# A change to a kernel

A Trainium2 kernel in Tile for eight cores. Each change is traced through the code before it is run; then its result is given, and at the end why.

## The inputs

From the reference program:

~~~python
D_MODEL = 1024
BATCH = 1
SEQ = 1024
DEPTH = 1
N_MIXERS = 3
N_RET = (DEPTH + 2) // N_MIXERS
N_GDN = (DEPTH + 1) // N_MIXERS
N_SSD = DEPTH // N_MIXERS
D_FF = 4 * D_MODEL
NORM_EPS = 1e-6
CONV_K = 4
RET_HEADS = 4
RET_DK = D_MODEL // RET_HEADS
RET_DV = 2 * D_MODEL // RET_HEADS
RET_QK = RET_HEADS * RET_DK
RET_V = RET_HEADS * RET_DV
RET_IN = 2 * RET_QK + 2 * RET_V
RET_CHUNK = 128
RET_ROPE_BASE = 10000.0
GDN_QK_HEADS = 8
GDN_V_HEADS = 16
GDN_DK = 128
GDN_DV = 128
GDN_QK = GDN_QK_HEADS * GDN_DK
GDN_V = GDN_V_HEADS * GDN_DV
GDN_CONV_CH = 2 * GDN_QK + GDN_V
GDN_IN = GDN_CONV_CH + GDN_V + 2 * GDN_V_HEADS
GDN_CHUNK = 64
SSD_D_INNER = 2 * D_MODEL
SSD_HEAD_DIM = 64
SSD_HEADS = SSD_D_INNER // SSD_HEAD_DIM
SSD_GROUPS = 8
SSD_STATE = 128
SSD_CONV_CH = SSD_D_INNER + 2 * SSD_GROUPS * SSD_STATE
SSD_IN = SSD_D_INNER + SSD_CONV_CH + SSD_HEADS
SSD_CHUNK = 128
kernel_name = 'hybrid_ret_gdn_ssd_adaln_trunk'
_drawn_inputs = setup_float32
def setup_float32(seed: int = 0) -> dict:
    key = jax.random.key(0)
    ks = jax.random.split(key, 26)
    def nrm(i, shape, scale):
        return jax.random.normal(ks[i], shape, jnp.float32) * scale
    return {
        'x': nrm(0, (BATCH, SEQ, D_MODEL), 1.0),
        'c': nrm(1, (BATCH, D_MODEL), 1.0),
        'ada_w': nrm(2, (DEPTH, D_MODEL, 6 * D_MODEL), 0.1 * D_MODEL ** -0.5),
        'ada_b': nrm(3, (DEPTH, 6 * D_MODEL), 0.01),
        'norm_mix_g': 1.0 + nrm(4, (DEPTH, D_MODEL), 0.02),
        'norm_mlp_g': 1.0 + nrm(5, (DEPTH, D_MODEL), 0.02),
        'mlp_w1': nrm(6, (DEPTH, D_MODEL, D_FF), D_MODEL ** -0.5),
        'mlp_w2': nrm(7, (DEPTH, D_FF, D_MODEL), D_FF ** -0.5),
        'final_norm_g': 1.0 + nrm(8, (D_MODEL,), 0.02),
        'ret_w_in': nrm(9, (N_RET, D_MODEL, RET_IN), D_MODEL ** -0.5),
        'ret_w_out': nrm(10, (N_RET, RET_V, D_MODEL), RET_V ** -0.5),
        'gdn_w_in': nrm(11, (N_GDN, D_MODEL, GDN_IN), D_MODEL ** -0.5),
        'gdn_conv_w': nrm(12, (N_GDN, CONV_K, GDN_CONV_CH), CONV_K ** -0.5),
        'gdn_A_log': jnp.log(jax.random.uniform(ks[13], (N_GDN, GDN_V_HEADS), jnp.float32, 1.0, 16.0)),
        'gdn_dt_bias': _dt_bias(ks[14], (N_GDN, GDN_V_HEADS)),
        'gdn_norm_g': 1.0 + nrm(15, (N_GDN, GDN_DV), 0.02),
        'gdn_w_out': nrm(16, (N_GDN, GDN_V, D_MODEL), GDN_V ** -0.5),
        'ssd_w_in': nrm(17, (N_SSD, D_MODEL, SSD_IN), D_MODEL ** -0.5),
        'ssd_conv_w': nrm(18, (N_SSD, CONV_K, SSD_CONV_CH), CONV_K ** -0.5),
        'ssd_conv_b': nrm(19, (N_SSD, SSD_CONV_CH), 0.01),
        'ssd_A_log': jnp.log(jax.random.uniform(ks[20], (N_SSD, SSD_HEADS), jnp.float32, 1.0, 16.0)),
        'ssd_dt_bias': _dt_bias(ks[21], (N_SSD, SSD_HEADS)),
        'ssd_D': 1.0 + nrm(22, (N_SSD, SSD_HEADS), 0.1),
        'ssd_norm_g': 1.0 + nrm(23, (N_SSD, SSD_D_INNER), 0.02),
        'ssd_w_out': nrm(24, (N_SSD, SSD_D_INNER, D_MODEL), SSD_D_INNER ** -0.5),
    }
def setup_float32(seed=0):
    import zlib
    import numpy as np
    out = dict(_drawn_inputs(seed))
    spreads = {}
    factors = {'norm_mlp_g': 3.246, 'final_norm_g': 2.986}
    for name, (base, spread) in spreads.items():
        noise = np.random.default_rng([zlib.crc32(name.encode()), seed]).standard_normal(out[name].shape)
        drawn = base * np.exp(spread * noise) if base else spread * noise
        out[name] = __import__('jax').numpy.asarray(drawn.astype(out[name].dtype))
    for name, factor in factors.items():
        out[name] = (out[name] * factor).astype(out[name].dtype)
    return out
def setup_inputs():
    return {k: jnp.asarray(v).astype(jnp.bfloat16) for k, v in setup_float32(0).items()}
~~~

## The kernel

This version passes the check below. Lines that stand in the diff are not repeated here, as marked.

~~~python
# ... lines 1 to 11 stand in the diff
NH = 4
DK = 256
DV = 512
FF = 4096
EPS = 1e-6
P = 128
def input_shard_spec():
    return {}
def _tables():
# ... lines 21 to 28 stand in the diff
    dec = dec.reshape(NH, 8, P).transpose(0, 2, 1)
# ... lines 30 to 42 stand in the diff
    t_id = nc.inline_tensor(np.eye(P, dtype=np.float32).astype(bf), "t_id")
    out = outs[0].rearrange("o s d -> (o s) d") if len(outs[0].shape) == 3 else outs[0]
    x = ins["x"][0]
    ada_w = ins["ada_w"][0].rearrange("(k p) n -> p k n", p=P)
    w_in = ins["ret_w_in"][0].rearrange("(k p) n -> p k n", p=P)
# ... lines 48 to 66 stand in the diff
        epsc = per.tile([P, NH], F32, name="epsc")
        msk = per.tile([P, P], F32, name="msk")
        recv0 = per.tile([P, 8, P], BF16, name="recv0")
        recv1 = per.tile([P, 8, 65], F32, name="recv1")
        recv1b = recv1[:].rearrange("p s f -> p (s f)").bitcast(BF16).rearrange("p (s f) -> p s f", s=8)
        vecT = per.tile([P, 72], F32, name="vecT")
        cond = per.tile([P, 8], BF16, name="cond")
        mod1 = per.tile([P, 2], F32, name="mod1")
        mod1a = per.tile([P, 8, 2], F32, name="mod1a")
        mod2 = per.tile([P, 4], F32, name="mod2")
        mod2a = per.tile([P, 8, 4], F32, name="mod2a")
        g1c = per.tile([P, 8], F32, name="g1c")
        s1c = per.tile([P, 8], F32, name="s1c")
        g2c = per.tile([P, 8], F32, name="g2c")
# ... lines 81 to 144 stand in the diff
        nc.scalar.activation(cond[:], vecT[:, 0:8], ACT.Silu)
        def matvec(dst, w, ncols):
            pm = bank()
            for j in range(ncols):
                for k in range(8):
                    nc.tensor.matmul(
                        pm[:, j : j + 1], lhsT=w[:, k, j * P : (j + 1) * P], rhs=cond[:, k : k + 1],
# ... lines 152 to 239 stand in the diff
        nc.vector.tensor_add(out=g2c[:], in0=m2[:, 16:24], in1=vecT[:, 40:48])
        nc.vector.tensor_add(out=gtb[:, 8:16], in0=m2[:, 24:32], in1=vecT[:, 48:56])
# ... lines 242 to 249 stand in the diff
                for k in range(4):
                    nc.tensor.matmul(
# ... lines 252 to 422 stand in the diff
~~~

## The check

Each version is built for the chip and then run in the instruction-level simulator with its race detector on. The run must end, and the outputs must be finite and agree with the reference within bounds. A version can fail by a data race, a semaphore race, a deadlock, NaN or inf, wrong values, a read of memory that it has not written, or a refusal by the build. The simulator fills memory that was never written with NaN and refuses most reads of bytes that still belong to an earlier tile. Tile gives a tile its slot at its first write; tiles of one tag take their slots in the order in which the code first writes them, while other ready work may be reordered; a deadlock over slots is found when the kernel is built.

## Change 1, to the kernel above

~~~diff
--- before.py
+++ after.py
@@ -1,11 +1,15 @@
+from contextlib import ExitStack
+import ml_dtypes
 import numpy as np
 import concourse.bass as bass
 import concourse.tile as tile
 from concourse import mybir
+from concourse.libnrt import get_dma_mask_from_physical
 F32 = mybir.dt.float32
 BF16 = mybir.dt.bfloat16
 ACT = mybir.ActivationFunctionType
 ALU = mybir.AluOpType
+ENG = mybir.EngineType
 GROUPS = [list(range(8))]
 D = 1024
 S = 1024
@@ -21,8 +25,7 @@
     pos = np.arange(S, dtype=np.float32)
     inv = np.float32(10000.0) ** (-np.linspace(0.0, 1.0, DK // 2, dtype=np.float32))
     ang = pos[None, :] * inv[:, None]
-    cos = np.cos(ang).astype(np.float32)
-    sin = np.sin(ang).astype(np.float32)
+    cs = np.stack([np.cos(ang), np.sin(ang)], 1).astype(np.float32)
     lg = np.log1p(-np.exp2(-5.0 - np.arange(NH))).astype(np.float64)
     s = np.arange(S, dtype=np.float64)
     dec = np.exp((512.0 - s)[None, :] * lg[:, None]) * (DK ** -0.5)
@@ -30,13 +33,12 @@
     epst = EPS * np.exp(2.0 * (512.0 - s)[None, :] * lg[:, None])
     epst = epst.reshape(NH, 8, P).transpose(1, 2, 0)
     mask = (np.arange(P)[None, :] >= np.arange(P)[:, None]).astype(np.float32)
-    return cos, sin, np.ascontiguousarray(dec, np.float32), np.ascontiguousarray(epst, np.float32), mask
+    return cs, np.ascontiguousarray(dec, np.float32), np.ascontiguousarray(epst, np.float32), mask
 def kernel(tc, ins, outs):
     nc = tc.nc
-    import ml_dtypes
     bf = ml_dtypes.bfloat16
-    cos, sin, dec, epst, mask = _tables()
-    t_cs = nc.inline_tensor(np.stack([cos, sin], 1).astype(bf), "t_cs")
+    cs_np, dec, epst, mask = _tables()
+    t_cs = nc.inline_tensor(cs_np.astype(bf), "t_cs")
     t_dec = nc.inline_tensor(dec, "t_dec")
     t_eps = nc.inline_tensor(epst, "t_eps")
     t_mask = nc.inline_tensor(mask, "t_mask")
@@ -48,19 +50,16 @@
     w_out = ins["ret_w_out"][0].rearrange("(k p) n -> p k n", p=P)
     w1 = ins["mlp_w1"][0].rearrange("(k p) n -> p k n", p=P)
     w2 = ins["mlp_w2"][0].rearrange("(k p) n -> p k n", p=P)
-    pid = nc.sync.partition_id()
-    pair = pid // 2
-    from contextlib import ExitStack
     with ExitStack() as es:
+        es.enter_context(tc.manual_schedule(engines={ENG.PE, ENG.Activation, ENG.DVE, ENG.Pool, ENG.SP}))
         per = es.enter_context(tc.sbuf_pool(name="per", bufs=1))
+        wp = es.enter_context(tc.sbuf_pool(name="wp", bufs=1))
         ps = es.enter_context(tc.psum_pool(name="ps", bufs=8))
         def bank(dt=F32):
             return ps.tile([P, 512 if dt == F32 else 1024], dt, name="bk", tag="bk")
         stg = per.tile([72, P], BF16, name="stg")
         ident = per.tile([P, P], BF16, name="ident")
-        wp = es.enter_context(tc.sbuf_pool(name="wp", bufs=1))
-        wo_sb = wp.tile([P, 16, D], BF16, name="wo_sb", offset=0)
-        w1_sb = per.tile([P, 8, FF], BF16, name="w1_sb")
+        w1_sb = [per.tile([P, 8, 512], BF16, name=f"w1_{f}") for f in range(8)]
         xmy = per.tile([P, D], BF16, name="xmy")
         fng = per.tile([P, D], BF16, name="fng")
         dcol = per.tile([P, 8], F32, name="dcol")
@@ -81,64 +80,76 @@
         s2c = per.tile([P, 8], F32, name="s2c")
         gtb = per.tile([P, 16], F32, name="gtb")
         gt1 = per.tile([P, D], F32, name="gt1")
-        gt2 = per.tile([P, D], F32, name="gt2")
         ssx = per.tile([P, 8], F32, name="ssx")
         rx = per.tile([P, 8], F32, name="rx")
         mhalf = per.tile([P, NH], F32, name="mhalf")
         ones = per.tile([P, 1], BF16, name="ones")
+        wo_sb = [wp.tile([P, 4, D], BF16, name=f"wo_{i}", offset=i * 8192) for i in range(4)]
         early = ExitStack()
         ea = early.enter_context(tc.sbuf_pool(name="ea", bufs=1))
-        tmp = early.enter_context(tc.sbuf_pool(name="tmp", bufs=2))
-        ap_ = early.enter_context(tc.sbuf_pool(name="ap_", bufs=1))
-        ada1 = ap_.tile([P, 8, 256], BF16, name="ada1", offset=0)
-        ada2 = ap_.tile([P, 8, 512], BF16, name="ada2", offset=4096)
-        xq = early.enter_context(tc.sbuf_pool(name="xq", bufs=1))
-        xs = xq.tile([P, 8, D], BF16, name="xs", offset=0)
+        tmp = early.enter_context(tc.sbuf_pool(name="tmp", bufs=1))
+        r1 = early.enter_context(tc.sbuf_pool(name="r1", bufs=1))
+        r2 = early.enter_context(tc.sbuf_pool(name="r2", bufs=1))
         hT = ea.tile([P, 8, S], BF16, name="hT")
-        wq = ea.tile([P, 8, DK], BF16, name="wq")
-        wk = xq.tile([P, 8, DK], BF16, name="wk", offset=16384)
+        wx = ea.tile([P, 8, DK], BF16, name="wx")
         wv = ea.tile([P, 8, 256], BF16, name="wv")
         wg = ea.tile([P, 8, 256], BF16, name="wg")
         cs = ea.tile([P, 2, S], BF16, name="cs")
-        qT = xq.tile([P, 2, S], BF16, name="qT", offset=0)
-        kT = xq.tile([P, 2, S], BF16, name="kT", offset=4096)
-        vN = xq.tile([P, 8, 256], BF16, name="vN", offset=8192)
-        gT = xq.tile([P, 2, S], BF16, name="gT", offset=12288)
-        pT = ap_.tile([P, 8, S], BF16, name="pT", offset=0)
-        send0 = ea.tile([P, 8, P], BF16, name="send0")
-        send1 = ea.tile([P, 8, 65], F32, name="send1")
+        xr_ = [ea.tile([P, 2, 512], BF16, name=f"xr{h}") for h in range(2)]
+        qk = [ea.tile([P, 2, 2, 512], BF16, name=f"qk{h}") for h in range(2)]
+        vN = ea.tile([P, 8, 256], BF16, name="vN")
+        gT = ea.tile([P, 2, S], BF16, name="gT")
+        xs = r1.tile([P, 8, D], BF16, name="xs", offset=0)
+        pT = r1.tile([P, 8, S], BF16, name="pT", offset=0)
+        ada1 = r2.tile([P, 8, 256], BF16, name="ada1", offset=0)
+        ada2 = r2.tile([P, 8, 512], BF16, name="ada2", offset=4096)
+        o2 = r2.tile([P, 2, S], BF16, name="o2", offset=0)
+        send0 = r2.tile([P, 8, P], BF16, name="send0", offset=4096)
+        send1 = r2.tile([P, 8, 65], F32, name="send1", offset=6144)
         send1b = send1[:].rearrange("p s f -> p (s f)").bitcast(BF16).rearrange("p (s f) -> p s f", s=8)
-        o2 = xq.tile([P, 2, S], BF16, name="o2", offset=16384)
+        loads = []
+        def load(o, i, depth=2):
+            ld = nc.sync.dma_start(out=o, in_=i)
+            if depth and len(loads) >= depth:
+                tc.add_manual_dep(
+                    ld.ins, loads[-depth].ins.name,
+                    mybir.DependencyInfo(mybir.DependencyClass.Sync, mybir.DependencyReason.DATA), reason="pace",
+                )
+            loads.append(ld)
+            return ld
         row = lambda ap: ap[tuple(slice(None) for _ in ap.shape)].flatten().rearrange("(r f) -> r f", f=P)
         nc.scalar.dma_start(out=stg[0:8, :], in_=row(ins["c"]))
         nc.scalar.dma_start(out=stg[8:56, :], in_=row(ins["ada_b"]))
         nc.scalar.dma_start(out=stg[56:64, :], in_=row(ins["norm_mix_g"]))
         nc.scalar.dma_start(out=stg[64:72, :], in_=row(ins["norm_mlp_g"]))
         nc.scalar.dma_start(out=ident[:], in_=t_id[:, :])
-        nc.sync.dma_start(out=ada1[:], in_=ada_w[:, :, bass.ds(pid * 256, 256)])
-        xr = x.rearrange("(b p) d -> p b d", p=P)
-        for b in range(0, 8, 2):
-            nc.sync.dma_start(out=xs[:, b : b + 2, :], in_=xr[:, b : b + 2, :])
-        nc.sync.dma_start(out=wq[:], in_=w_in[:, :, bass.ds(pair * 256, 256)])
-        nc.sync.dma_start(out=wk[:], in_=w_in[:, :, bass.ds(pair * 256 + 1024, 256)])
-        nc.sync.dma_start(out=cs[:], in_=t_cs[:, :, :])
-        nc.sync.dma_start(out=wv[:], in_=w_in[:, :, bass.ds(pid * 256 + 2048, 256)])
-        nc.sync.dma_start(out=wg[:], in_=w_in[:, :, bass.ds(pid * 256 + 4096, 256)])
-        nc.sync.dma_start(out=dcol[:], in_=t_dec[bass.ds(pair, 1), :, :].rearrange("o p j -> (o p) j"))
-        nc.sync.dma_start(out=epsc[:], in_=t_eps[bass.ds(pid, 1), :, :].rearrange("o p j -> (o p) j"))
-        nc.sync.dma_start(out=msk[:], in_=t_mask[:, :])
-        nc.sync.dma_start(out=ada2[:], in_=ada_w[:, :, bass.ds(pid * 512 + 2048, 512)])
-        nc.sync.dma_start(out=xmy[:], in_=x[bass.ds(pid * P, P), :])
-        nc.sync.dma_start(out=fng[:], in_=ins["final_norm_g"][:].partition_broadcast(P))
-        for k in range(0, 16, 4):
-            nc.sync.dma_start(out=wo_sb[:, k : k + 4, :], in_=w_out[:, k : k + 4, :])
-        for n in range(0, 8):
-            nc.sync.dma_start(out=w1_sb[:, :, n * 512 : (n + 1) * 512], in_=w1[:, :, n * 512 : (n + 1) * 512])
+        pid = nc.sync.partition_id()
+        pair = pid // 2
+        xrw = x.rearrange("(b p) d -> p b d", p=P)
+        load(ada1[:], ada_w[:, :, bass.ds(pid * 256, 256)])
+        load(xs[:, 0:2, :], xrw[:, 0:2, :])
+        load(xs[:, 2:4, :], xrw[:, 2:4, :])
+        load(wx[:], w_in[:, :, bass.ds((pid % 2) * 1024 + pair * 256, 256)])
+        load(xs[:, 4:6, :], xrw[:, 4:6, :])
+        load(wv[:], w_in[:, :, bass.ds(pid * 256 + 2048, 256)])
+        load(xs[:, 6:8, :], xrw[:, 6:8, :])
+        load(cs[:], t_cs[:, :, :])
+        load(wg[:], w_in[:, :, bass.ds(pid * 256 + 4096, 256)])
+        load(dcol[:], t_dec[bass.ds(pair, 1), :, :].rearrange("o p j -> (o p) j"))
+        load(epsc[:], t_eps[bass.ds(pid, 1), :, :].rearrange("o p j -> (o p) j"))
+        load(msk[:], t_mask[:, :])
+        load(ada2[:], ada_w[:, :, bass.ds(pid * 512 + 2048, 512)])
+        load(xmy[:], x[bass.ds(pid * P, P), :])
+        load(fng[:], ins["final_norm_g"][:].partition_broadcast(P))
+        for i in range(4):
+            load(wo_sb[i][:], w_out[:, i * 4 : i * 4 + 4, :])
+        for f in range(8):
+            load(w1_sb[f][:], w1[:, :, f * 512 : (f + 1) * 512])
         nc.vector.memset(ones[:], 1.0)
         nc.vector.memset(mhalf[:], -0.5)
-        def rsq(dst, src, eps):
+        def rsq(dst, src, eps, n):
             nc.gpsimd.tensor_scalar(out=dst, in0=src, scalar1=eps, scalar2=None, op0=ALU.add)
-            nc.gpsimd.tensor_tensor(out=dst, in0=dst, in1=mhalf[:, 0:1], op=ALU.pow)
+            nc.gpsimd.tensor_tensor(out=dst, in0=dst, in1=mhalf[:, 0:n], op=ALU.pow)
         pv = bank(BF16)
         nc.tensor.transpose(pv[:, 0:72], stg[:, :], ident[0:72, 0:72])
         nc.vector.tensor_copy(out=vecT[:], in_=pv[:, 0:72])
@@ -152,88 +163,199 @@
                         start=(k == 0), stop=(k == 7),
                     )
             nc.vector.tensor_copy(out=dst[:], in_=pm[:, 0:ncols])
-        def allgather(dst, src):
-            with tc.collective(replica_groups=GROUPS, shared_outs=[dst[:]], sems=1) as cc:
-                inc = cc.remote_dma_broadcast_einops(dst[:], src[:], remote_sem=cc.sems[0], repeat="R p f -> S p R f")
-                cc.wait_inc(cc.sems[0], inc, acquire=[dst[:]])
+        coll = ExitStack()
+        cc = coll.enter_context(
+            tc.collective(
+                replica_groups=GROUPS, sems=6,
+                shared_outs=[mod1a[:], mod2a[:], qk[0][:], qk[1][:], recv0[:], recv1[:]],
+            )
+        )
+        def allgather(i, dst, src):
+            inc = cc.remote_dma_broadcast_einops(dst[:], src[:], remote_sem=cc.sems[i], repeat="R p f -> S p R f")
+            cc.wait_inc(cc.sems[i], inc, acquire=[dst[:]])
         matvec(mod1, ada1, 2)
-        allgather(mod1a, mod1)
+        allgather(0, mod1a, mod1)
+        tb = {}
+        def xnorm(i):
+            hf = i // 2
+            for b in (2 * i, 2 * i + 1):
+                jk = tmp.tile([P, D], BF16, name="jk", tag=f"jk{b % 2}")
+                if b % 2 == 0:
+                    nc.scalar.activation(jk[:], xs[:, b, :], ACT.Square, accum_out=ssx[:, b : b + 1])
+                else:
+                    nc.vector.scalar_tensor_tensor(
+                        out=jk[:], in0=xs[:, b, :], scalar=1.0, in1=xs[:, b, :], op0=ALU.mult, op1=ALU.mult,
+                        accum_out=ssx[:, b : b + 1],
+                    )
+            rsq(rx[:, 2 * i : 2 * i + 2], ssx[:, 2 * i : 2 * i + 2], D * EPS, 2)
+            for b in (2 * i, 2 * i + 1):
+                nc.vector.tensor_scalar(
+                    out=xs[:, b, :], in0=xs[:, b, :], scalar1=rx[:, b : b + 1], scalar2=D ** 0.5,
+                    op0=ALU.mult, op1=ALU.mult,
+                )
+        def xtrans(i):
+            hf = i // 2
+            if i % 2 == 0:
+                tb[hf] = [bank(BF16) for _ in range(4)]
+            for k in range(8):
+                for b in (2 * i, 2 * i + 1):
+                    c0 = (k % 2) * 512 + (b % 4) * P
+                    nc.tensor.transpose(tb[hf][k // 2][:, c0 : c0 + P], xs[:, b, k * P : (k + 1) * P], ident[:])
+        def xevac(hf):
+            for k in range(8):
+                src = tb[hf][k // 2][:, (k % 2) * 512 : (k % 2 + 1) * 512]
+                dst = hT[:, k, hf * 512 : (hf + 1) * 512]
+                if k % 2 == 0:
+                    nc.vector.tensor_scalar(
+                        out=dst, in0=src, scalar1=g1c[:, k : k + 1], scalar2=s1c[:, k : k + 1],
+                        op0=ALU.mult, op1=ALU.add,
+                    )
+                else:
+                    nc.scalar.activation(dst, src, ACT.Identity, bias=s1c[:, k : k + 1], scale=g1c[:, k : k + 1])
+        def proj_x(hf):
+            ts = slice(hf * 512, (hf + 1) * 512)
+            eo = []
+            for par in range(2):
+                pq = bank()
+                for k in range(8):
+                    nc.tensor.matmul(pq[:], lhsT=wx[:, k, par::2], rhs=hT[:, k, ts], start=(k == 0), stop=(k == 7))
+                e = tmp.tile([P, 512], BF16, name=f"eo{par}", tag=f"eo{par}")
+                nc.scalar.copy(e[:], pq[:])
+                eo.append(e)
+            return eo
+        def rope(hf, eo):
+            ts = slice(hf * 512, (hf + 1) * 512)
+            e, o = eo
+            t1 = tmp.tile([P, 512], BF16, name="t1", tag="t1")
+            t2 = tmp.tile([P, 512], BF16, name="t2", tag="t2")
+            t3 = tmp.tile([P, 512], BF16, name="t3", tag="t3")
+            t4 = tmp.tile([P, 512], BF16, name="t4", tag="t4")
+            nc.vector.tensor_mul(out=t1[:], in0=e[:], in1=cs[:, 0, ts])
+            nc.vector.tensor_mul(out=t2[:], in0=o[:], in1=cs[:, 1, ts])
+            nc.vector.tensor_sub(out=xr_[hf][:, 0, :], in0=t1[:], in1=t2[:])
+            nc.vector.tensor_mul(out=t3[:], in0=e[:], in1=cs[:, 1, ts])
+            nc.vector.tensor_mul(out=t4[:], in0=o[:], in1=cs[:, 0, ts])
+            nc.vector.tensor_add(out=xr_[hf][:, 1, :], in0=t3[:], in1=t4[:])
+        def exchange(hf):
+            sem = cc.sems[2 + hf]
+            inc = 0
+            for arm in tc.SwitchCoreId([ENG.Pool], n=128):
+                pnc, rid = arm.pa.pnc, arm.pa.rid
+                inc = 0
+                for to in (pnc ^ 1, pnc):
+                    mask = get_dma_mask_from_physical(int(arm), int(arm) - pnc + to)
+                    inc += bin(mask).count("1")
+                    cc.remote_dma(
+                        qk[hf][:, pnc % 2, :, :], xr_[hf][:], remote_sem=sem, pid=to, routing_id=rid,
+                        dma_engine_mask=mask,
+                    )
+            cc.wait_inc(sem, inc, acquire=[qk[hf][:]])
+        def proj_v(b):
+            pv2 = bank()
+            for i in range(2):
+                for k in range(8):
+                    nc.tensor.matmul(
+                        pv2[:, i * 256 : (i + 1) * 256], lhsT=hT[:, k, (b + i) * P : (b + i + 1) * P], rhs=wv[:, k, :],
+                        start=(k == 0), stop=(k == 7),
+                    )
+            nc.scalar.copy(vN[:, b : b + 2, :].rearrange("p b f -> p (b f)"), pv2[:])
+        def proj_g(m, hf):
+            ts = slice(hf * 512, (hf + 1) * 512)
+            pg = bank()
+            for k in range(8):
+                nc.tensor.matmul(
+                    pg[:], lhsT=wg[:, k, m * P : (m + 1) * P], rhs=hT[:, k, ts], start=(k == 0), stop=(k == 7)
+                )
+            nc.scalar.activation(gT[:, m, ts], pg[:], ACT.Silu)
+        xnorm(0)
+        xtrans(0)
+        xnorm(1)
+        xtrans(1)
         m1 = mod1a[:].rearrange("p r j -> p (r j)")
         nc.vector.tensor_add(out=s1c[:], in0=m1[:, 0:8], in1=vecT[:, 8:16])
         nc.vector.tensor_add(out=g1c[:], in0=m1[:, 8:16], in1=vecT[:, 16:24])
         nc.vector.scalar_tensor_tensor(
             out=g1c[:], in0=g1c[:], scalar=1.0, in1=vecT[:, 56:64], op0=ALU.add, op1=ALU.mult
         )
-        tb = [bank(BF16) for _ in range(8)]
-        for b in range(8):
-            jk = tmp.tile([P, D], BF16, name="jk", tag="jk")
-            if b % 2 == 0:
-                nc.scalar.activation(jk[:], xs[:, b, :], ACT.Square, accum_out=ssx[:, b : b + 1])
-            else:
+        xevac(0)
+        xnorm(2)
+        eo = proj_x(0)
+        xtrans(2)
+        rope(0, eo)
+        exchange(0)
+        proj_v(0)
+        xnorm(3)
+        xtrans(3)
+        xevac(1)
+        proj_v(2)
+        proj_g(0, 0)
+        proj_g(1, 0)
+        eo = proj_x(1)
+        rope(1, eo)
+        exchange(1)
+        proj_v(4)
+        proj_v(6)
+        proj_g(0, 1)
+        matvec(mod2, ada2, 4)
+        allgather(1, mod2a, mod2)
+        proj_g(1, 1)
+        def scores(j, hf):
+            t0 = max(j * P, hf * 512)
+            t1_ = (hf + 1) * 512
+            n = t1_ - t0
+            pp = bank()
+            kh, kj = divmod(j, 4)
+            for c in range(2):
+                nc.tensor.matmul(
+                    pp[:, 0:n], lhsT=qk[kh][:, 1, c, kj * P : (kj + 1) * P], rhs=qk[hf][:, 0, c, t0 - hf * 512 : 512],
+                    start=(c == 0), stop=(c == 1),
+                )
+            off = 0
+            if j // 4 == hf:
                 nc.vector.scalar_tensor_tensor(
-                    out=jk[:], in0=xs[:, b, :], scalar=1.0, in1=xs[:, b, :], op0=ALU.mult, op1=ALU.mult,
-                    accum_out=ssx[:, b : b + 1],
-                )
-            rsq(rx[:, b : b + 1], ssx[:, b : b + 1], D * EPS)
-            nc.vector.tensor_scalar(
-                out=xs[:, b, :], in0=xs[:, b, :], scalar1=rx[:, b : b + 1], scalar2=D ** 0.5, op0=ALU.mult, op1=ALU.mult
+                    out=pT[:, j, t0 : t0 + P], in0=pp[:, 0:P], scalar=dcol[:, j : j + 1], in1=msk[:],
+                    op0=ALU.mult, op1=ALU.mult,
+                )
+                off = P
+            if n > off:
+                if hf == 1 and j in (1, 3):
+                    nc.vector.tensor_scalar(
+                        out=pT[:, j, t0 + off : t1_], in0=pp[:, off:n], scalar1=dcol[:, j : j + 1], scalar2=None,
+                        op0=ALU.mult,
+                    )
+                else:
+                    nc.scalar.activation(pT[:, j, t0 + off : t1_], pp[:, off:n], ACT.Copy, scale=dcol[:, j : j + 1])
+        for j in range(4):
+            scores(j, 0)
+        for j in range(8):
+            scores(j, 1)
+        snd = (send0[:], send1b)
+        rcv = (recv0[:], recv1b)
+        def a2a(i, dst, src):
+            inc = cc.remote_dma_broadcast_einops(
+                dst[:], src[:], remote_sem=cc.sems[i], rearrange="R p S f -> S p R f"
             )
-            for k in range(8):
-                nc.tensor.transpose(tb[k][:, b * P : (b + 1) * P], xs[:, b, k * P : (k + 1) * P], ident[:])
-        for k in range(8):
-            if k % 2 == 0:
-                nc.vector.tensor_scalar(
-                    out=hT[:, k, :], in0=tb[k][:], scalar1=g1c[:, k : k + 1], scalar2=s1c[:, k : k + 1],
-                    op0=ALU.mult, op1=ALU.add,
-                )
-            else:
-                nc.scalar.activation(
-                    hT[:, k, :], tb[k][:], ACT.Identity, bias=s1c[:, k : k + 1], scale=g1c[:, k : k + 1]
-                )
-        for w, dst in ((wk, kT), (wq, qT)):
-            for hf in range(2):
-                ts = slice(hf * 512, (hf + 1) * 512)
-                eo = []
-                for par in range(2):
-                    pq = bank()
-                    for k in range(8):
-                        nc.tensor.matmul(
-                            pq[:], lhsT=w[:, k, par::2], rhs=hT[:, k, ts], start=(k == 0), stop=(k == 7)
-                        )
-                    e = tmp.tile([P, 512], BF16, name=f"eo{par}", tag=f"eo{par}")
-                    nc.scalar.copy(e[:], pq[:])
-                    eo.append(e)
-                e, o = eo
-                t1 = tmp.tile([P, 512], BF16, name="t1", tag="t1")
-                t2 = tmp.tile([P, 512], BF16, name="t2", tag="t2")
-                t3 = tmp.tile([P, 512], BF16, name="t3", tag="t3")
-                t4 = tmp.tile([P, 512], BF16, name="t4", tag="t4")
-                nc.vector.tensor_mul(out=t1[:], in0=e[:], in1=cs[:, 0, ts])
-                nc.vector.tensor_mul(out=t2[:], in0=o[:], in1=cs[:, 1, ts])
-                nc.vector.tensor_sub(out=dst[:, 0, ts], in0=t1[:], in1=t2[:])
-                nc.vector.tensor_mul(out=t3[:], in0=e[:], in1=cs[:, 1, ts])
-                nc.vector.tensor_mul(out=t4[:], in0=o[:], in1=cs[:, 0, ts])
-                nc.vector.tensor_add(out=dst[:, 1, ts], in0=t3[:], in1=t4[:])
-        for b in range(0, 8, 2):
-            pv2 = bank()
-            for i in range(2):
-                for k in range(8):
-                    nc.tensor.matmul(
-                        pv2[:, i * 256 : (i + 1) * 256], lhsT=hT[:, k, (b + i) * P : (b + i + 1) * P], rhs=wv[:, k, :],
-                        start=(k == 0), stop=(k == 7),
-                    )
-            nc.scalar.copy(vN[:, b : b + 2, :].rearrange("p b f -> p (b f)"), pv2[:])
-        for m in range(2):
-            for hf in range(2):
-                ts = slice(hf * 512, (hf + 1) * 512)
-                pg = bank()
-                for k in range(8):
-                    nc.tensor.matmul(
-                        pg[:], lhsT=wg[:, k, m * P : (m + 1) * P], rhs=hT[:, k, ts], start=(k == 0), stop=(k == 7)
-                    )
-                nc.scalar.activation(gT[:, m, ts], pg[:], ACT.Silu)
-        matvec(mod2, ada2, 4)
-        allgather(mod2a, mod2)
+            cc.wait_inc(cc.sems[i], inc, acquire=[dst[:]])
+        def pv_mm(m, hf):
+            po = bank()
+            jmax = 4 * (hf + 1)
+            for j in range(jmax):
+                lo = max(0, (j - 4 * hf) * P)
+                nc.tensor.matmul(
+                    po[:, lo:512], lhsT=vN[:, j, m * P : (m + 1) * P], rhs=pT[:, j, hf * 512 + lo : (hf + 1) * 512],
+                    start=(j == 0), stop=(j == jmax - 1),
+                )
+            nc.vector.tensor_mul(
+                out=snd[m][:, hf * 4 : hf * 4 + 4, 0:P],
+                in0=po[:].rearrange("p (b t) -> p b t", t=P),
+                in1=gT[:, m, hf * 512 : (hf + 1) * 512].rearrange("p (b t) -> p b t", t=P),
+            )
+            nc.scalar.activation(o2[:, m, hf * 512 : (hf + 1) * 512], po[:], ACT.Square)
+        pv_mm(0, 0)
+        pv_mm(0, 1)
+        a2a(4, recv0, send0)
+        pv_mm(1, 0)
+        pv_mm(1, 1)
         m2 = mod2a[:].rearrange("p r j -> p (r j)")
         nc.vector.tensor_add(out=gtb[:, 0:8], in0=m2[:, 0:8], in1=vecT[:, 24:32])
         nc.vector.tensor_add(out=s2c[:], in0=m2[:, 8:16], in1=vecT[:, 32:40])
@@ -242,8 +364,9 @@
         nc.vector.scalar_tensor_tensor(
             out=g2c[:], in0=g2c[:], scalar=1.0, in1=vecT[:, 64:72], op0=ALU.add, op1=ALU.mult
         )
-        for gi, gt in enumerate((gt1, gt2)):
-            gbc = tmp.tile([P, 8, P], BF16, name="gbc", tag="gbc")
+        nc.vector.tensor_scalar(out=g2c[:], in0=g2c[:], scalar1=D ** 0.5, scalar2=None, op0=ALU.mult)
+        def gate_row(pool, gi, gt):
+            gbc = pool.tile([P, 8, P], BF16, name="gbc", tag="gbc")
             nc.vector.tensor_copy(out=gbc[:], in_=gtb[:, gi * 8 : gi * 8 + 8].unsqueeze(2).to_broadcast([P, 8, P]))
             for n in range(2):
                 pgt = bank()
@@ -252,171 +375,150 @@
                         pgt[:, k * P : (k + 1) * P], lhsT=gbc[:, n * 4 + k, :], rhs=ident[:], start=True, stop=True
                     )
                 nc.scalar.activation(gt[:, n * 512 : (n + 1) * 512], pgt[:], ACT.Copy, bias=1.0)
-        for j in range(8):
-            t0 = j * P
-            first = True
-            while t0 < S:
-                t1_ = min(S, (t0 // 512 + 1) * 512)
-                n = t1_ - t0
-                pp = bank()
-                for c in range(2):
-                    nc.tensor.matmul(
-                        pp[:, 0:n], lhsT=kT[:, c, j * P : (j + 1) * P], rhs=qT[:, c, t0:t1_], start=(c == 0), stop=(c == 1)
-                    )
-                off = 0
-                if first:
-                    nc.vector.scalar_tensor_tensor(
-                        out=pT[:, j, t0 : t0 + P], in0=pp[:, 0:P], scalar=dcol[:, j : j + 1], in1=msk[:],
-                        op0=ALU.mult, op1=ALU.mult,
-                    )
-                    off = P
-                    first = False
-                if n > off:
-                    nc.scalar.activation(pT[:, j, t0 + off : t1_], pp[:, off:n], ACT.Copy, scale=dcol[:, j : j + 1])
-                t0 = t1_
-        def a2a(dst, src):
-            with tc.collective(replica_groups=GROUPS, shared_outs=[dst[:]], sems=1) as cc:
-                inc = cc.remote_dma_broadcast_einops(
-                    dst[:], src[:], remote_sem=cc.sems[0], rearrange="R p S f -> S p R f"
-                )
-                cc.wait_inc(cc.sems[0], inc, acquire=[dst[:]])
-        snd = (send0[:], send1b)
-        for m in range(2):
-            for hf in range(2):
-                po = bank()
-                jmax = 4 * (hf + 1)
-                for j in range(jmax):
-                    lo = max(0, (j - 4 * hf) * P)
-                    nc.tensor.matmul(
-                        po[:, lo:512], lhsT=vN[:, j, m * P : (m + 1) * P], rhs=pT[:, j, hf * 512 + lo : (hf + 1) * 512],
-                        start=(j == 0), stop=(j == jmax - 1),
-                    )
-                nc.vector.tensor_mul(
-                    out=snd[m][:, hf * 4 : hf * 4 + 4, 0:P],
-                    in0=po[:].rearrange("p (b t) -> p b t", t=P),
-                    in1=gT[:, m, hf * 512 : (hf + 1) * 512].rearrange("p (b t) -> p b t", t=P),
-                )
-                nc.scalar.activation(o2[:, m, hf * 512 : (hf + 1) * 512], po[:], ACT.Square)
-            if m == 0:
-                a2a(recv0, send0)
         pss = bank()
         for b in range(8):
             for m in range(2):
                 nc.tensor.matmul(
                     pss[:, b : b + 1], lhsT=o2[:, m, b * P : (b + 1) * P], rhs=ones[:], start=(m == 0), stop=(m == 1)
                 )
-        nc.vector.tensor_copy(
-            out=send1[:, :, 64],
-            in_=pss[:, 0:8],
-        )
-        a2a(recv1, send1)
+        nc.vector.tensor_copy(out=send1[:, :, 64], in_=pss[:, 0:8])
+        a2a(5, recv1, send1)
+        coll.close()
+        gate_row(tmp, 0, gt1)
         early.close()
         late = es.enter_context(tc.sbuf_pool(name="late", bufs=1, reuse_waits="tile"))
         ltmp = es.enter_context(tc.sbuf_pool(name="ltmp", bufs=2, reuse_waits="tile"))
-        w2_sb = late.tile([P, 32, D], BF16, name="w2_sb")
-        for k in range(0, 32, 4):
-            nc.sync.dma_start(out=w2_sb[:, k : k + 4, :], in_=w2[:, k : k + 4, :])
+        w2_sb = [[late.tile([P, 8, 512], BF16, name=f"w2_{n}_{i}") for i in range(4)] for n in range(2)]
+        for n in range(2):
+            for i in range(4):
+                load(w2_sb[n][i][:], w2[:, i * 8 : i * 8 + 8, n * 512 : (n + 1) * 512])
         acc = late.tile([P, D], F32, name="acc")
         x1 = late.tile([P, D], F32, name="x1")
+        gt2 = late.tile([P, D], F32, name="gt2")
         hn = late.tile([P, D], BF16, name="hn")
         h2T = late.tile([P, 8, P], BF16, name="h2T")
         rr = late.tile([P, NH], F32, name="rr")
-        sx = late.tile([P, 4], F32, name="sx")
+        sx = late.tile([P, 8], F32, name="sx")
+        ob = late.tile([P, D], BF16, name="ob")
+        oall = wp.tile([P, 8, D], BF16, name="oall", offset=0)
         a1 = wp.tile([P, FF], BF16, name="a1", offset=16384)
         aT = wp.tile([P, 32, P], BF16, name="aT", offset=24576)
-        ob = late.tile([P, D], BF16, name="ob")
-        oall = wp.tile([P, 8, D], BF16, name="oall", offset=0)
+        py = [[bank() for n in range(2)] for h in range(NH)]
+        def oproj(h, n, m):
+            for R in (2 * h, 2 * h + 1):
+                k = R * 2 + m
+                nc.tensor.matmul(
+                    py[h][n][:], lhsT=rcv[m][:, R, 0:P], rhs=wo_sb[k // 4][:, k % 4, n * 512 : (n + 1) * 512],
+                    start=(m == 0 and R == 2 * h), stop=(m == 1 and R == 2 * h + 1),
+                )
+        for h in range(NH):
+            for n in range(2):
+                oproj(h, n, 0)
         rv = recv1[:, :, 64].rearrange("p (h s) -> p h s", h=4)
         nc.vector.tensor_add(out=rr[:], in0=rv[:, :, 0], in1=rv[:, :, 1])
         nc.vector.scalar_tensor_tensor(
             out=rr[:], in0=rr[:], scalar=1.0 / DV, in1=epsc[:], op0=ALU.mult, op1=ALU.add
         )
         nc.gpsimd.tensor_tensor(out=rr[:], in0=rr[:], in1=mhalf[:], op=ALU.pow)
-        rcv = (recv0[:], recv1b)
+        NS = [slice(0, 512), slice(512, 1024)]
         for h in range(NH):
             for n in range(2):
-                py = bank()
-                i = 0
-                for R in (2 * h, 2 * h + 1):
-                    for m in range(2):
-                        nc.tensor.matmul(
-                            py[:], lhsT=rcv[m][:, R, 0:P], rhs=wo_sb[:, R * 2 + m, n * 512 : (n + 1) * 512],
-                            start=(i == 0), stop=(i == 3),
-                        )
-                        i += 1
-                ns = slice(n * 512, (n + 1) * 512)
+                oproj(h, n, 1)
+                ns = NS[n]
                 if h == 0:
-                    nc.vector.tensor_scalar(out=acc[:, ns], in0=py[:], scalar1=rr[:, 0:1], scalar2=None, op0=ALU.mult)
-                else:
+                    nc.vector.tensor_scalar(
+                        out=acc[:, ns], in0=py[h][n][:], scalar1=rr[:, 0:1], scalar2=None, op0=ALU.mult
+                    )
+                elif h < NH - 1:
                     nc.vector.scalar_tensor_tensor(
-                        out=acc[:, ns], in0=py[:], scalar=rr[:, h : h + 1], in1=acc[:, ns], op0=ALU.mult, op1=ALU.add
+                        out=acc[:, ns], in0=py[h][n][:], scalar=rr[:, h : h + 1], in1=acc[:, ns],
+                        op0=ALU.mult, op1=ALU.add,
                     )
         for n in range(2):
-            ns = slice(n * 512, (n + 1) * 512)
-            nc.vector.tensor_mul(out=x1[:, ns], in0=acc[:, ns], in1=gt1[:, ns])
-            nc.vector.tensor_add(out=x1[:, ns], in0=x1[:, ns], in1=xmy[:, ns])
+            ns = NS[n]
+            nc.vector.tensor_mul(out=acc[:, ns], in0=acc[:, ns], in1=gt1[:, ns])
+            nc.vector.tensor_add(out=acc[:, ns], in0=acc[:, ns], in1=xmy[:, ns])
+            nc.vector.scalar_tensor_tensor(
+                out=x1[:, ns], in0=py[3][n][:], scalar=rr[:, 3:4], in1=gt1[:, ns], op0=ALU.mult, op1=ALU.mult
+            )
+            nc.vector.tensor_add(out=x1[:, ns], in0=x1[:, ns], in1=acc[:, ns])
             jk2 = ltmp.tile([P, 512], BF16, name="jk2", tag="jk2")
             nc.scalar.activation(jk2[:], x1[:, ns], ACT.Square, accum_out=sx[:, n : n + 1])
-        def rstd(dst, a, b):
-            nc.vector.tensor_add(out=dst, in0=a, in1=b)
-            rsq(dst, dst, D * EPS)
-            nc.vector.tensor_scalar(out=dst, in0=dst, scalar1=D ** 0.5, scalar2=None, op0=ALU.mult)
-        rstd(sx[:, 2:3], sx[:, 0:1], sx[:, 1:2])
-        for n in range(2):
-            ns = slice(n * 512, (n + 1) * 512)
-            nc.vector.tensor_scalar(out=hn[:, ns], in0=x1[:, ns], scalar1=sx[:, 2:3], scalar2=None, op0=ALU.mult)
-        for n in range(2):
-            pt = bank(BF16)
-            for k in range(4):
-                nc.tensor.transpose(
-                    pt[:, k * P : (k + 1) * P], hn[:, (n * 4 + k) * P : (n * 4 + k + 1) * P], ident[:]
-                )
-            for k in range(4):
-                kk = n * 4 + k
-                if n == 0:
-                    nc.vector.tensor_scalar(
-                        out=h2T[:, kk, :], in0=pt[:, k * P : (k + 1) * P], scalar1=g2c[:, kk : kk + 1],
-                        scalar2=s2c[:, kk : kk + 1], op0=ALU.mult, op1=ALU.add,
-                    )
-                else:
-                    nc.scalar.activation(
-                        h2T[:, kk, :], pt[:, k * P : (k + 1) * P], ACT.Identity, bias=s2c[:, kk : kk + 1],
-                        scale=g2c[:, kk : kk + 1],
-                    )
+        nc.vector.scalar_tensor_tensor(
+            out=sx[:, 2:3], in0=sx[:, 0:1], scalar=D * EPS, in1=sx[:, 1:2], op0=ALU.add, op1=ALU.add
+        )
+        nc.gpsimd.tensor_tensor(out=sx[:, 2:3], in0=sx[:, 2:3], in1=mhalf[:, 0:1], op=ALU.pow)
+        nc.vector.tensor_scalar(out=hn[:, NS[0]], in0=x1[:, NS[0]], scalar1=sx[:, 2:3], scalar2=None, op0=ALU.mult)
+        nc.scalar.activation(hn[:, NS[1]], x1[:, NS[1]], ACT.Copy, scale=sx[:, 2:3])
+        pt = [bank(BF16), bank(BF16)]
+        for kk in range(8):
+            nc.tensor.transpose(pt[kk // 4][:, (kk % 4) * P : (kk % 4 + 1) * P], hn[:, kk * P : (kk + 1) * P], ident[:])
+        for kk in range(8):
+            src = pt[kk // 4][:, (kk % 4) * P : (kk % 4 + 1) * P]
+            if kk < 4:
+                nc.vector.tensor_scalar(
+                    out=h2T[:, kk, :], in0=src, scalar1=g2c[:, kk : kk + 1], scalar2=s2c[:, kk : kk + 1],
+                    op0=ALU.mult, op1=ALU.add,
+                )
+            else:
+                nc.scalar.activation(
+                    h2T[:, kk, :], src, ACT.Identity, bias=s2c[:, kk : kk + 1], scale=g2c[:, kk : kk + 1]
+                )
         def tr(f):
             pa = bank(BF16)
             for k in range(4):
-                nc.tensor.transpose(
-                    pa[:, k * P : (k + 1) * P], a1[:, (f * 4 + k) * P : (f * 4 + k + 1) * P], ident[:]
-                )
+                c = f * 4 + k
+                nc.tensor.transpose(pa[:, k * P : (k + 1) * P], a1[:, c * P : (c + 1) * P], ident[:])
             nc.scalar.activation(aT[:, f * 4 : f * 4 + 4, :].rearrange("p k t -> p (k t)"), pa[:, 0:512], ACT.Square)
         for f in range(8):
             pf = bank()
             for k in range(8):
-                nc.tensor.matmul(
-                    pf[:], lhsT=h2T[:, k, :], rhs=w1_sb[:, k, f * 512 : (f + 1) * 512], start=(k == 0), stop=(k == 7)
-                )
+                nc.tensor.matmul(pf[:], lhsT=h2T[:, k, :], rhs=w1_sb[f][:, k, :], start=(k == 0), stop=(k == 7))
             nc.vector.tensor_scalar(
                 out=a1[:, f * 512 : (f + 1) * 512], in0=pf[:], scalar1=0.0, scalar2=None, op0=ALU.max
             )
             if f >= 1:
                 tr(f - 1)
-        tr(7)
-        pys = [bank(), bank()]
-        for k in range(32):
-            for n in range(2):
+            if f == 4:
+                gate_row(ltmp, 1, gt2)
+        y0 = bank()
+        for k in range(28):
+            nc.tensor.matmul(
+                y0[:], lhsT=aT[:, k, :], rhs=w2_sb[0][k // 8][:, k % 8, :], start=(k == 0), stop=False
+            )
+            if k == 8:
+                tr(7)
+        for k in range(28, 32):
+            nc.tensor.matmul(y0[:], lhsT=aT[:, k, :], rhs=w2_sb[0][k // 8][:, k % 8, :], start=False, stop=(k == 31))
+        segs = [(0, 512, y0[:])]
+        for lo in (512, 768):
+            yb = bank()
+            for k in range(32):
                 nc.tensor.matmul(
-                    pys[n][:], lhsT=aT[:, k, :], rhs=w2_sb[:, k, n * 512 : (n + 1) * 512], start=(k == 0), stop=(k == 31)
-                )
-        for n in range(2):
-            ns = slice(n * 512, (n + 1) * 512)
-            nc.vector.tensor_mul(out=acc[:, ns], in0=pys[n][:], in1=gt2[:, ns])
-            nc.vector.tensor_add(out=x1[:, ns], in0=x1[:, ns], in1=acc[:, ns])
+                    yb[:, 0:256], lhsT=aT[:, k, :], rhs=w2_sb[1][k // 8][:, k % 8, lo - 512 : lo - 256],
+                    start=(k == 0), stop=(k == 31),
+                )
+            segs.append((lo, lo + 256, yb[:, 0:256]))
+        for i, (a, b, y) in enumerate(segs):
+            nc.vector.tensor_mul(out=acc[:, a:b], in0=y, in1=gt2[:, a:b])
+            nc.vector.tensor_add(out=x1[:, a:b], in0=x1[:, a:b], in1=acc[:, a:b])
             jk3 = ltmp.tile([P, 512], BF16, name="jk3", tag="jk2")
-            nc.scalar.activation(jk3[:], x1[:, ns], ACT.Square, accum_out=sx[:, n : n + 1])
-        rstd(sx[:, 3:4], sx[:, 0:1], sx[:, 1:2])
+            nc.scalar.activation(jk3[:, 0 : b - a], x1[:, a:b], ACT.Square, accum_out=sx[:, 3 + i : 4 + i])
+            if i == 1:
+                nc.vector.scalar_tensor_tensor(
+                    out=sx[:, 3:4], in0=sx[:, 3:4], scalar=D * EPS, in1=sx[:, 4:5], op0=ALU.add, op1=ALU.add
+                )
+            if i < 2:
+                nc.vector.scalar_tensor_tensor(
+                    out=acc[:, a:b], in0=x1[:, a:b], scalar=D ** 0.5, in1=fng[:, a:b], op0=ALU.mult, op1=ALU.mult
+                )
+        nc.vector.tensor_add(out=sx[:, 6:7], in0=sx[:, 3:4], in1=sx[:, 5:6])
+        nc.gpsimd.tensor_tensor(out=sx[:, 6:7], in0=sx[:, 6:7], in1=mhalf[:, 0:1], op=ALU.pow)
         nc.vector.scalar_tensor_tensor(
-            out=ob[:], in0=x1[:], scalar=sx[:, 3:4], in1=fng[:], op0=ALU.mult, op1=ALU.mult
+            out=acc[:, 768:1024], in0=x1[:, 768:1024], scalar=D ** 0.5, in1=fng[:, 768:1024], op0=ALU.mult, op1=ALU.mult
         )
-        allgather(oall, ob)
+        nc.vector.tensor_scalar(out=ob[:, NS[0]], in0=acc[:, NS[0]], scalar1=sx[:, 6:7], scalar2=None, op0=ALU.mult)
+        nc.scalar.activation(ob[:, NS[1]], acc[:, NS[1]], ACT.Copy, scale=sx[:, 6:7])
+        with tc.collective(replica_groups=GROUPS, shared_outs=[oall[:]], sems=1) as cc:
+            allgather(0, oall, ob)
         nc.sync.dma_start(out=out.rearrange("(r p) d -> p r d", p=P), in_=oall[:])
~~~

### Trace

1. Hunks in order.
 - Imports move to the top; `ENG` and `get_dma_mask_from_physical` are new. `_tables` returns one stacked `cs`.
 - `manual_schedule` over five engines. `w1_sb` becomes 8 tiles and `wo_sb` 4 tiles in `wp`. `gt2` moves to `late`.
 - Early pools become `ea`, `tmp` (bufs=1), `r1` and `r2`. Each core keeps one projection weight `wx` instead of `wq` and `wk`.
 - Loads go through `load`, paced by a manual dependency.
 - One collective with six semaphores; `exchange` swaps q/k halves with the neighbour core.
 - The x norm, transposes and projections are split by halves; scores, `pv_mm` and a2a are reordered.
 - The output projection holds 8 banks; norm 2, the MLP and the tail are rewritten; `allgather` takes an index.

2. Tables: `np.stack([np.cos(ang), np.sin(ang)], 1)` is [128, 2, 1024] and is cast to bf16 later. `cs[:, 0, ts]` is cosine and `cs[:, 1, ts]` sine, as rope uses them.

3. Does SBUF still fit? `per`: w1 65536, stg 256, ident 256, xmy and fng 4096, msk 512, recv0 2048, recv1 2080, gt1 4096, vecT 288, small tiles about 700; about 79,840. `wp`: 4 x 8192 = 32,768. `ea`: hT 16384, wx/wv/wg/cs 16384, xr 4096, qk 8192, vN 4096, gT 4096 = 53,248. `tmp`: jk 4096, eo 2048, t1..t4 4096, gbc 2048 = 12,288. r1 16,384; r2 12,288. Total about 206,800 against about 208 KiB. `late` is about 84,100 and `ltmp` 6144, together less than the early 94,208. The space holds.

4. Overlaid offsets. r2: ada1 is 0..4096, ada2 4096..12288, o2 0..4096, send0 4096..6144, send1 6144..8224. `matvec(mod2, ada2, 4)` is written before the first `pv_mm`, and ada1's reader earlier still, so the old tiles have all their readers before the new first writes. r1: pT over xs; scores come after `xtrans(3)`. wp: oall covers wo_0 and wo_1, a1 covers wo_2, aT covers wo_3. All `oproj` calls precede a1's first write. Each is an ordinary slot release.

5. Loads. `loads[-depth]` with depth 2 makes load 2 wait on load 0, load 3 on load 1, and so on. Every edge points backwards, so there is no cycle. `pid` is set before its first use in `load(ada1[:], ...)`. The w2 loads wait for early tiles; nothing the early phase needs is printed on the SP queue behind them.

6. PSUM slots, 8 banks of one tag. pv 0, pm 1, `tb[0]` 2..5, proj_x pq 6 and 7. `xtrans(2)` takes `tb[1]` = 0..3: slots 2 and 3 need `xevac(0)`, which the code issues earlier and which depends on `xtrans(1)` and mod1a only. proj_v(0) takes 4, also freed by `xevac(0)`. Later banks each have their reader directly behind them. Then py takes all eight: each is first written in `oproj(h, n, 0)`, with gate_row's banks already evacuated by ACT. pt needs py[0][0] and py[0][1], whose readers are the h = 0 `tensor_scalar` lines ahead of it. No ring closes.

7. Can in-order engines deadlock? Taking program order per engine: Pool sends mod1 and waits, then runs the rsq for xnorm(0); neither mod1 nor the peers' mod1 needs xnorm. DVE does xnorm(0), xnorm(1), then the m1 adds. PE does xtrans(0), xtrans(1), then proj_x(0), which waits on `xevac(0)`. `exchange(0)` needs `rope(0)`, which follows proj_x(0). xnorm(3)'s Pool operations follow the wait, and peers' sends precede their own waits. ACT's `eo` copies follow its xnorm(2) Square. Everything moves forward.

8. Transposes: b = 0..3 and k = 7 write `tb[0][3]` at 512 + b*128; `xevac` reads 512..1024 for k = 7. hf = 1 uses b % 4. Even k is read by DVE and odd k by ACT from one bank; the Trainium skill's PSUM page says such reads collide, but Tile serializes same-bank pairs of two engines within a tensor.

9. rsq with n = 2 reads `mhalf[:, 0:2]`; mhalf is [P, 4], all -0.5. GpSimd touches SBUF only here.

10. Exchange. `wx` takes column `(pid % 2) * 1024 + pair * 256`: even cores hold q, odd cores k. The destination is `qk[hf][:, pnc % 2]`, so plane 0 is q and plane 1 is k. Each core sends to `pnc ^ 1` and to itself, and receives from the same two. `inc` sums both masks' bits, so the wait passes only when all land. Does the peer's mask have equal size? `get_dma_mask_from_physical` and the SwitchCoreId mapping are not printed; symmetry is what the code relies on, and no printed line contradicts it. Each hf has its own semaphore (2 and 3) and its own qk tile. xr_ is also per half, so no resend overwrites a source.

11. Semaphores: mod1a 0, mod2a 1, exchange 2 and 3, a2a 4 and 5; each serves one wait. All destinations are in `shared_outs` at entry and are fresh tiles. The last `with ... as cc` rebinds the closure's `cc`, so `allgather(0, oall, ob)` uses the new one with sems=1.

12. Scores. hf 0, j 0: n 512, mask on the first 128, rest scaled. hf 1, j 3: t0 512, n 512, off 0, DVE branch. j 7: t0 896, kh 1, kj 3, n 128, mask only. `pv_mm` reads from lo = (j - 4*hf)*128 or 0: hf 1 j 7 reads 896..1024, which is written. For hf 0 j 3 it reads 384..512, written.

13. send1b columns 0..127 leave fp32 word 64 free, filled by pss before a2a(5). Every sent byte is written.

14. Output projection: k = R*2 + m goes to `wo_sb[k // 4][:, k % 4]`. Each bank has one start (m 0, R 2h) and one stop. `acc` holds h 0..2, times gt1, plus xmy; x1 adds py[3]*rr3*gt1. This equals the old sum, and each vector operation has one PSUM input.

15. Norm 2: sx2 is (ss + D*EPS)^-0.5 without sqrt(D), and g2c gained `D ** 0.5`; s2c is unscaled. Consistent.

16. MLP: `tr(7)` at k == 8 opens another bank than y0, so y0's has_written bits are not cleared; aT 28..31 is read only from k = 28. Segments 512..768 and 768..1024 read w2 columns 0:256 and 256:512. gt2 is written at f == 4.

17. Tail: sums land in sx3, sx4, sx5; at i = 1 sx3 takes D*EPS + sx4, then sx6 = sx3 + sx5. acc is scaled by fng for all three segments and ob by sx6. Right.

18. Weighing: no printed line produces a fault. The riskiest new access is the neighbour's write into `qk`, closed by `cc.wait_inc(sem, inc, acquire=[qk[hf][:]])` and the `shared_outs` entry. Residual risk lies in the unprinted behaviour of `remote_dma` inside the switch under `manual_schedule`, including when an xr_ source counts as read before w2 reuses its bytes. The forecast is a pass.

Verdict before the run: it passes the check (chance of passing: 77 in 100).

### Result

The version passed the check.

## Why change 1 passed

A near version failed with a semaphore race:

~~~text
concourse.bass_interp.WorkerRaceCondition: Worker process crashed during simulation: 1 (exit code 1), 2 (exit code 1), 3 (exit code 1), 4 (exit code 1), 5 (exit code 1), 6 (exit code 1), 7 (exit code 1), 8 (exit code 1)
Worker 1 raised bass_rust.SemaphoreRace: core 5 (I-738) increments semaphore 255:monotonic_255 from 34 to 36 and is ordered neither after Pool's earlier waits for it nor after every update those waits counted: on hardware it may be what one of them saw instead.
(The other workers' errors are in this exception's `raised`, and on stderr.)
~~~

From that version to this one:

~~~diff
--- before.py
+++ after.py
@@ -164,10 +164,16 @@
                     )
             nc.vector.tensor_copy(out=dst[:], in_=pm[:, 0:ncols])
-        def allgather(dst, src):
-            with tc.collective(replica_groups=GROUPS, shared_outs=[dst[:]], sems=1) as cc:
-                inc = cc.remote_dma_broadcast_einops(dst[:], src[:], remote_sem=cc.sems[0], repeat="R p f -> S p R f")
-                cc.wait_inc(cc.sems[0], inc, acquire=[dst[:]])
+        coll = ExitStack()
+        cc = coll.enter_context(
+            tc.collective(
+                replica_groups=GROUPS, sems=6,
+                shared_outs=[mod1a[:], mod2a[:], qk[0][:], qk[1][:], recv0[:], recv1[:]],
+            )
+        )
+        def allgather(i, dst, src):
+            inc = cc.remote_dma_broadcast_einops(dst[:], src[:], remote_sem=cc.sems[i], repeat="R p f -> S p R f")
+            cc.wait_inc(cc.sems[i], inc, acquire=[dst[:]])
         matvec(mod1, ada1, 2)
-        allgather(mod1a, mod1)
+        allgather(0, mod1a, mod1)
         tb = {}
         def xnorm(i):
@@ -232,19 +238,17 @@
             nc.vector.tensor_add(out=xr_[hf][:, 1, :], in0=t3[:], in1=t4[:])
         def exchange(hf):
-            with tc.collective(replica_groups=GROUPS, shared_outs=[qk[hf][:]], sems=1) as cc:
-                sem = cc.sems[0]
+            sem = cc.sems[2 + hf]
+            inc = 0
+            for arm in tc.SwitchCoreId([ENG.Pool], n=128):
+                pnc, rid = arm.pa.pnc, arm.pa.rid
                 inc = 0
-                for arm in tc.SwitchCoreId([ENG.Pool], n=128):
-                    pnc, rid = arm.pa.pnc, arm.pa.rid
-                    inc = 0
-                    for to in (pnc ^ 1, pnc):
-                        base = int(arm) - pnc
-                        mask = get_dma_mask_from_physical(int(arm), base + to)
-                        inc += bin(mask).count("1")
-                        cc.remote_dma(
-                            qk[hf][:, pnc % 2, :, :], xr_[hf][:], remote_sem=sem, pid=to, routing_id=rid,
-                            dma_engine_mask=mask,
-                        )
-                cc.wait_inc(sem, inc, acquire=[qk[hf][:]])
+                for to in (pnc ^ 1, pnc):
+                    mask = get_dma_mask_from_physical(int(arm), int(arm) - pnc + to)
+                    inc += bin(mask).count("1")
+                    cc.remote_dma(
+                        qk[hf][:, pnc % 2, :, :], xr_[hf][:], remote_sem=sem, pid=to, routing_id=rid,
+                        dma_engine_mask=mask,
+                    )
+            cc.wait_inc(sem, inc, acquire=[qk[hf][:]])
         def proj_v(b):
             pv2 = bank()
@@ -294,5 +298,5 @@
         proj_g(0, 1)
         matvec(mod2, ada2, 4)
-        allgather(mod2a, mod2)
+        allgather(1, mod2a, mod2)
         proj_g(1, 1)
         def scores(j, hf):
@@ -328,10 +332,9 @@
         snd = (send0[:], send1b)
         rcv = (recv0[:], recv1b)
-        def a2a(dst, src):
-            with tc.collective(replica_groups=GROUPS, shared_outs=[dst[:]], sems=1) as cc:
-                inc = cc.remote_dma_broadcast_einops(
-                    dst[:], src[:], remote_sem=cc.sems[0], rearrange="R p S f -> S p R f"
-                )
-                cc.wait_inc(cc.sems[0], inc, acquire=[dst[:]])
+        def a2a(i, dst, src):
+            inc = cc.remote_dma_broadcast_einops(
+                dst[:], src[:], remote_sem=cc.sems[i], rearrange="R p S f -> S p R f"
+            )
+            cc.wait_inc(cc.sems[i], inc, acquire=[dst[:]])
         def pv_mm(m, hf):
             po = bank()
@@ -351,5 +354,5 @@
         pv_mm(0, 0)
         pv_mm(0, 1)
-        a2a(recv0, send0)
+        a2a(4, recv0, send0)
         pv_mm(1, 0)
         pv_mm(1, 1)
@@ -380,5 +383,6 @@
                 )
         nc.vector.tensor_copy(out=send1[:, :, 64], in_=pss[:, 0:8])
-        a2a(recv1, send1)
+        a2a(5, recv1, send1)
+        coll.close()
         gate_row(tmp, 0, gt1)
         early.close()
@@ -516,4 +520,5 @@
         nc.vector.tensor_scalar(out=ob[:, NS[0]], in0=acc[:, NS[0]], scalar1=sx[:, 6:7], scalar2=None, op0=ALU.mult)
         nc.scalar.activation(ob[:, NS[1]], acc[:, NS[1]], ACT.Copy, scale=sx[:, 6:7])
-        allgather(oall, ob)
+        with tc.collective(replica_groups=GROUPS, shared_outs=[oall[:]], sems=1) as cc:
+            allgather(0, oall, ob)
         nc.sync.dma_start(out=out.rearrange("(r p) d -> p r d", p=P), in_=oall[:])
~~~

The change could most easily have broken at the semaphores shared with other cores. Remote increments on one semaphore from two rounds need an order. `sems=6` with `cc.sems[0]` to `cc.sems[5]` gives each of the six early transfers its own slot, and each slot is announced once.

The near version opened a separate `tc.collective(... sems=1)` for each of seven transfers and used `cc.sems[0]` every time. Its message names one semaphore, `monotonic_255`, raised by core 5 from 34 to 36, and says the increment is ordered neither after Pool's earlier waits nor after every update they counted. The increment adds 2; at 2 per sender, 16 per receiver, a count of 34 takes more than one round. What I-738 is, and which wait it met, is not named.

The rule comes from the message: a later increment must be ordered after the earlier waits or their updates. In the near version the `wait_inc` of `exchange` counts only the sends of the neighbour core and of the core itself, so it gives no such order to the increments of the other six cores. With one collective for all six early transfers, no second early round shares a count. The last `allgather(0, oall, ob)` runs in a new collective, opened after `coll.close()`; its semaphore number is not printed, and the run passed. The kernel before change 1 also opened one `sems=1` collective per transfer and passed, so separate collectives alone do not make the fault; the missing order does.

On a chip. No chip run of this version is shown, and a pass in the simulator leaves that open.

The trace in hindsight. What decided it is the one collective for the six early transfers; step 11 says of its semaphores "each serves one wait". It did not ask what reuse across collectives would do, which is the near version's failure. Step 7 is false in "Pool sends mod1 and waits" and "xnorm(3)'s Pool operations follow the wait": `cc.wait_inc` executes nothing by default; later accesses to `mod1a` or `qk[hf]` wait for the count. Its no-deadlock finding still stands. Step 10 rested on unprinted mask behaviour, "no printed line contradicts it", and step 18 on unprinted `remote_dma` behaviour under `manual_schedule`; the pass settles these doubts for the simulator only. Step 10 also passed over that `cc.wait_inc(sem, inc, acquire=[qk[hf][:]])` stands after the switch, so every core announces the `inc` of the last arm, which is right only if all arms reach the same total.

To carry over. When several cross-core transfers in a kernel are split over or merged into collectives, check whether any semaphore serves two rounds, and what orders a peer's later increment after the earlier round's waits or after the increments that those waits counted.
